# A change to a kernel

A Trainium2 kernel in raw Bass. Each change is traced through the code before it is run; then its result is given, and at the end why.

## The inputs

From the reference program:

~~~python
D_MODEL = 1024
BATCH = 1
SEQ = 512
DEPTH = 1
GRID_W = 64
CTX_LEN = 256
N_MIXERS = 4
D_FF = 4 * D_MODEL
N_MOD = 6
EPS = 1e-6
CONV_W = 3
HG_HEAD_DIM = 128
HG_HEADS = D_MODEL // HG_HEAD_DIM
HG_CHUNK = 32
S5_GROUP = 16
S5_GROUPS = D_MODEL // S5_GROUP
S5_STATE = 64
S5_DT_MIN = 1e-3
S5_DT_MAX = 1e-1
NA_HEADS = 16
NA_HEAD_DIM = D_MODEL // NA_HEADS
NA_ROWS = 8
NA_COLS = 16
NA_STRIP = 2 * NA_COLS
DEPTH_2 = 2
N_ATTN_HEADS = 8
HEAD_DIM = D_MODEL // 16
ATTN_DIM = N_ATTN_HEADS * HEAD_DIM
Q_BLOCK = 128
FORGET_BIAS_MEAN = 3.0
POOL_WINDOWS = (2, 4, 8, 16)
N_POOL_GROUPS = len(POOL_WINDOWS)
POOL_GROUP_DIM = D_MODEL // 8
POOL_DIM = N_POOL_GROUPS * POOL_GROUP_DIM
EVEN_IN_DIM = 3 * ATTN_DIM + N_ATTN_HEADS + POOL_DIM
EVEN_MIX_DIM = ATTN_DIM + POOL_DIM
CONV_DIM = D_MODEL
CONV_WIDTH = 31
D_FF_2 = 2816
FFN_CONV_WIDTH = 3
N_EVEN = (DEPTH_2 + 1) // 2
N_ODD = DEPTH_2 // 2
_drawn_inputs = setup_inputs
def setup_inputs(seed=0):
    out = dict(first_inputs(seed))
    for name, value in second_inputs(seed + 1).items():
        if name != "x":
            out[name + "_2"] = value
    return out
def setup_inputs(seed=0):
    import zlib
    import numpy as np
    out = dict(_drawn_inputs(seed))
    spreads = {}
    factors = {'norm_gains': 3.136,
     'even_q_norm_g_2': 6.268,
     'even_k_norm_g_2': 4.957,
     'odd_dw_b_2': 3.386,
     'odd_ln_b_2': 6.951,
     'ffn_conv_b_2': 3.341,
     'odd_norm_g_2': 3.405,
     'odd_ln_g_2': 3.218}
    for name, (base, spread) in spreads.items():
        noise = np.random.default_rng([zlib.crc32(name.encode()), seed]).standard_normal(out[name].shape)
        drawn = base * np.exp(spread * noise) if base else spread * noise
        out[name] = jnp.asarray(drawn.astype(out[name].dtype))
    for name, factor in factors.items():
        out[name] = (out[name] * factor).astype(out[name].dtype)
    return out
~~~

## The kernel

This version passes the check below. Parts that the changes do not touch are left out, as marked.

~~~python
from contextlib import ExitStack
import concourse.bass as bass
from concourse import mybir
F32 = mybir.dt.float32
F32R = mybir.dt.float32r
ALU = mybir.AluOpType
ACT = mybir.ActivationFunctionType
AX = mybir.AxisListType
ds = bass.ds
P = 128
T = 512
TB = T // P
D = 1024
DC = D // P
# ... lines 15 to 31 left out
UW = 256
# ... lines 33 to 35 left out
U_EVEN = U_MLP + 32
U_EOUT = U_EVEN + 8
U_PW1 = U_EOUT + 4 + 34
# ... lines 39 to 57 left out
S_EPS, S_BF, S_CS, S_MOD, S_DUMP = 0, 1, 2, 10, 58
# ... lines 59 to 66 left out
def halves(u, n):
    return u * 2 + (n - 2 * FIRST)
# ... lines 69 to 84 left out
def roots(stat, half=1):
# ... lines 86 to 97 left out
def program(nc, i, out):
    ctx = ExitStack()
    with ctx:
        base = (nc.sbuf_base + 63) // 64 * 64
        def at(name, kib, shape, dt=F32):
            return nc.alloc_sbuf_tensor_at(name, shape, dt, offset=base + int(kib * 1024))
        def sem(name):
            return ctx.enter_context(nc.semaphore(name))
# ... lines 106 to 113 left out
        WH_3 = at("WH_3", 64, [P, 8, UW], F32R)
        WL_3 = at("WL_3", 72, [P, 8, UW], F32R)
# ... lines 116 to 118 left out
        RAW = at("RAW", 80, [P, 2, 8, UW])
        WH = at("WH", 96, [P, 2, 8, UW], F32R)
        WL = at("WL", 112, [P, 2, 8, UW], F32R)
        Y = at("Y", 128, [P, DC, T])
        XROW = at("XROW", 128, [P, TB, D])
        ARAW_2 = at("ARAW_2", 156.5, [P, 2, 8, UW])
# ... lines 125 to 138 left out
        ARAW = at("ARAW", 172.5, [P, 2, 8, UW])
# ... lines 140 to 146 left out
        PRD = at("PRD", 64, [P, RING, T])
        SQS = at("SQS", 76, [P, T])
        WP = at("WP", 184.625, [P, 4, P])
# ... lines 150 to 155 stand in the diff
        PR = at("PR", 180.625, [P, 2, T])
        PT = at("PT", 188.625, [P, 2, T])
        TA = at("TA", 188.5, [P, 2, T])
# ... lines 159 to 178 left out
        def sc_(k, n=1):
            return small[:, k:k + n]
        s_raw = [sem("unit_loaded_even"), sem("unit_loaded_odd")]
        s_gate = [sem("gate_columns_loaded_even"), sem("gate_columns_loaded_odd")]
        s_hi, s_lo = sem("half_unit_hi"), sem("half_unit_lo")
        s_raw0 = [None] + [sem(f"first_pieces_loaded_{i}") for i in range(1, 4)]
        s_hi0, s_lo0 = sem("first_piece_hi"), sem("first_piece_lo")
        s_mm, s_ev = sem("unit_multiplied"), sem("unit_banks_emptied")
# ... lines 187 to 207 left out
        sp_g = sem("unscaled_split_hi")
        s_rt, s_rc, s_vr = sem("root_turned"), sem("root_columns"), sem("last_v_rows")
        s_pn, e_g = sem("postnorm_scaled"), sem("logit_scaled")
# ... lines 211 to 217 stand in the diff
        e_u, e_w = sem("pool_input"), sem("window_step")
        s_wp, e_mx, s_pm, e_ph = sem("pool_w"), sem("pool_mixed"), sem("pool_product"), sem("pool_hi")
        q_p, q_h, q_l = (sem("qk_" + x) for x in ("scaled", "hi", "lo"))
# ... lines 221 to 246 left out
        def first_unit(u, i):
            k = slice(2 * i, 2 * i + 2)
            if u < 2:
                return RAW[:, 1 - u, k, :], WH[:, 1 - u, k, :], WL[:, 1 - u, k, :]
            return RAW_3[:, k, :], WH_3[:, k, :], WL_3[:, k, :]
        def wview(name, layer=0):
            return i[name][layer].rearrange("(k p) n -> p k n", p=P)
        @block.sync
        def _(sp):
            def load(u, j, w, c0, k0=0, kn=8):
                if isinstance(u, int) and u < FIRST + 2:
                    sp.wait_ge(s_lo0, pieces(3, u - FIRST))
                else:
                    sp.wait_ge(s_lo, halves(u - 2, 2))
                sp.dma_start(RAW[:, j, 0:kn, :], w[:, k0:k0 + kn, ds(c0, UW)]).then_inc(s_raw[j], 16)
            def load_mod(a):
                if a == 9:
                    sp.wait_ge(s_ap, 3)
                else:
                    sp.wait_ge(s_ad, 3 if a == 8 else a - 5)
                sp.dma_start(ARAW[:, a % 2], ada[:, :, a * UW:a * UW + UW]).then_inc(s_ar[a % 2], 16)
            def load_first_mod(i, part):
                a = (4 + i, i)[part]
                if i >= 2:
                    sp.wait_ge((s_ad, s_ap)[part], i - 1)
                dst, done = ((ARAW, s_ar), (ARAW_2, s_ar2))[i % 2]
                sp.dma_start(dst[:, part], ada[:, :, a * UW:a * UW + UW]).then_inc(done[part], 16)
# ... lines 274 to 280 left out
            def rows(name, ap, n):
                t, r = ROWS[name]
                sp.dma_start(VROW[r:r + n, t, :], ap).then_inc(s_vin if t else s_vin0, 16)
# ... lines 284 to 291 left out
            for b in range(TB):
                sp.dma_start(XROW[:, b, :], i["x"][0, b * P:b * P + P, :]).then_inc(s_xin[b], 16)
# ... lines 294 to 319 left out
            sp.dma_start(small[0:8, S_BF:S_BF + 1], i["even_b_f_2"].rearrange("a h -> h a")).then_inc(s_vin2, 16)
# ... lines 321 to 334 left out
            for g in range(4):
                if g == 3:
                    sp.wait_ge(s_ad, 20)
                    sp.dma_start(FRAW[:, :, :], ein[:, :, 1536:1536 + P]).then_inc(s_fw, 16)
                    sp.dma_start(WP[:, :, :], i["even_w_pool_2"][0].rearrange("g c d -> c g d")).then_inc(s_wp, 16)
# ... lines 340 to 349 left out
            eout = wview("even_w_out_2")
            def load_head(h):
                slot, tile, rows = h % SLOTS, h // 2, slice(h % 2 * DH, h % 2 * DH + DH)
                part, place = slot // 2, slot % 2
                sp.wait_ge(q_l, (3, 4, 7, 8)[tile])
                if h == 0:
                    sp.wait_ge(e_c, 13)
                    sp.wait_ge(s_zero, 3)
                if h == 2:
                    sp.wait_ge(s_mm, U_EVEN + 8)
                if h >= SLOTS:
                    sp.wait_ge(a_s, 4 * (h - SLOTS) + 4)
                for dst, src in ((QHL[part][0:DH, place, :], QKH[rows, tile, :]),
# ... lines 363 to 369 left out
                    sp.dma_start(dst.bitcast(F32), src.bitcast(F32)).then_inc(s_hd[slot], 16)
                if 2 <= h < SLOTS:
                    for dst, src in ((QR[1][DH + 2:DH + 4, place, :], QR[0][DH + 2:DH + 4, place, :]),
                                     (KR[1][DH:DH + 2, place, :], KR[0][DH:DH + 2, place, :])):
                        sp.dma_start(dst.bitcast(F32), src.bitcast(F32)).then_inc(s_hd[slot], 16)
            load(U_EOUT, 0, eout, 0)
            load_head(0)
            load_head(1)
            load(U_EOUT + 1, 1, eout, UW)
            load_head(2)
            load_head(3)
            load_head(4)
            load_head(5)
            load(U_EOUT + 2, 0, eout, 2 * UW)
# ... lines 384 to 405 stand in the diff
            with sp.Fori(0, 2) as it:
                for j in range(2):
                    load(it * 2 + (U_PW2 + j), j, pw2, it * (2 * UW) + j * UW)
            feed_forward(1)
            rows_out = out[0].rearrange("(b p) d -> p b d", p=P)
            for n in range(3):
                sp.wait_ge(s_yc, 2 * n + 4)
                sp.dma_start(rows_out[:, :, n * UW:n * UW + UW], XROW[:, :, n * UW:n * UW + UW]).then_inc(s_out, 16)
            for b in range(TB):
                sp.wait_ge(s_ya, b + 1)
                sp.dma_start(out[0, b * P:b * P + P, 3 * UW:D], XROW[:, b, 3 * UW:D]).then_inc(s_out, 16)
            sp.wait_ge(s_out, 16 * (3 + TB))
        @block.gpsimd
        def _(pool):
            for m, v in ((IDENT, 0.0), (ONES, 1.0), (BD, 0.0), (MASK, 0.0)):
                pool.memset(m[:, :].bitcast(F32), v).then_inc(s_const0, 1)
            pool.memset(sc_(S_EPS), EPS).then_inc(s_const, 1)
# ... lines 423 to 436 left out
            pool.tensor_tensor(SHP[:, :, :], ARAW[:, 1, :, P:UW], sc_(S_CS, 8)[:, :, None].to_broadcast([P, 8, P]), ALU.mult
                               ).then_inc(s_sh, 1)
            for n, half in enumerate((4, 2, 1)):
# ... lines 440 to 454 left out
            pool.wait_ge(s_mm, U_MLP + 32)
# ... lines 456 to 478 left out
            def add_scaled(n):
                for k in range(1, TAPS_ADD[n]):
                    before = added_tap(n, k)
                    if n < DC - 2 and k == ADDS_AHEAD[n] + 1:
                        pool.wait_ge(s_lo, halves(U_PW1 + n + 3, 2))
# ... lines 484 to 512 left out
        def _(act):
            def hi_half(u, j, half, kn=8):
                if half == 0:
                    act.wait_ge(s_mm, u - 2 if isinstance(u, int) and u < FIRST + 2 else u - 1)
                    act.wait_ge(s_raw[j], u * 8 - (16, 8)[j])
                    if isinstance(u, int) and U_PW1 <= u < U_PW2:
                        act.wait_ge(s_gate[j], (u - U_PW1 - j) * 8 + 16)
                a, b = (0, 4) if half == 0 else (4, kn)
                act.activation(WH[:, j, a:b, :], RAW[:, j, a:b, :], ACT.Copy).then_inc(s_hi, 1)
# ... lines 522 to 532 left out
            def rms(stat, scale, bank=ST_BANK):
                act.wait_ge(s_ss, roots(stat))
                act.activation(R[:, :], PS_[:, bank, :], ACT.Ln, bias=sc_(S_EPS), scale=scale).then_inc(s_ln, 1)
                act.wait_ge(s_ln, roots(stat))
                act.activation(R[:, :], R[:, :], ACT.Exp, scale=-0.5).then_inc(s_r, 1)
            def split_shift(m, gs, sh, chunks=range(DC)):
                for c in chunks:
# ... lines 540 to 543 left out
                    act.activation(XH[:, c, :], TF[:, c % 2, :], ACT.Copy).then_inc(sp_h, 1)
            def first_hi(i, units=range(FIRST)):
                for u in units:
# ... lines 547 to 551 left out
                    act.activation(hi, raw, ACT.Copy).then_inc(s_hi0, 1)
            def root_of_rows():
# ... lines 554 to 561 left out
                act.activation(sc_(S_RR, TB), sc_(S_RS, TB), ACT.Ln, bias=sc_(S_EPS), scale=1.0 / D).then_inc(s_ln, 1)
# ... lines 563 to 566 left out
                for b in range(TB):
                    act.activation(TF[:, 1, b * P:b * P + P], IDENT[:, :].bitcast(F32), ACT.Copy, scale=sc_(S_RR + b)
# ... lines 569 to 574 left out
            def half_rms(half):
                n = roots(ST_X3, half)
                act.wait_ge(s_ss, n)
                act.activation(R[:, tokens(half)], PS_[:, HALF_BANKS[half], 0:TH], ACT.Ln, bias=sc_(S_EPS), scale=1.0 / D
                               ).then_inc(s_ln, 1)
                act.wait_ge(s_ln, n)
                act.activation(R[:, tokens(half)], R[:, tokens(half)], ACT.Exp, scale=-0.5).then_inc(s_r, 1)
            def split_half_pair(half, p):
                act.wait_ge(sp_t, 16 + 4 * half + p + 1)
# ... lines 584 to 589 stand in the diff
            act.wait_ge(s_ve, 1)
            act.activation(sc_(S_CS, 8), col("c", 0, 8), ACT.Silu).then_inc(s_cs, 1)
            act.preload_act_table_set(LN_EXP)
# ... lines 593 to 604 left out
            for u in range(12):
                v = split_in(u)
                if v is not None:
                    hi_half(v, v % 2, 0)
                step = u // 3
                if u % 3 == 1:
                    for c in range(2):
                        n = 2 * step + c
                        act.wait_ge(c_z, n + 1)
                        act.activation(TA[:, c, :], ZP[:, c, 1:T + 1], ACT.Copy, scale=col("sc_conv", 8 + n)
                                       ).then_inc(c_t, 1)
                if v is not None:
                    hi_half(v, v % 2, 1)
                if u == 2:
                    act.wait_ge(s_vt, 3)
                if u % 3 == 2:
                    for c in range(2):
                        n = 2 * step + c
                        act.wait_ge(c_g, n + 1)
                        act.activation(HH[:, n, :], TA[:, c, :], ACT.Copy).then_inc(c_h, 1)
# ... lines 625 to 667 left out
            act.wait_ge(s_fw, 16)
            act.activation(FH[:, :, :], FRAW[:, :, :], ACT.Copy).then_inc(s_fh, 1)
# ... lines 670 to 688 left out
            def tile_squares(m):
# ... lines 690 to 692 left out
                for n in (m, m + 1):
# ... lines 694 to 696 left out
                    act.activation(SQH[:, n % 2, :], SQT[:, QK_TILES[n], :], ACT.Copy).then_inc(e_hi, 1)
# ... lines 698 to 705 left out
            def scaled_hi(m):
                for n in (m, m + 1):
                    act.wait_ge(q_p, n + 1)
                    act.activation(QKH[:, QK_TILES[n], :], QK[:, QK_TILES[n], :], ACT.Copy).then_inc(q_h, 1)
            act.activation(BDR[:, :], BD[:, :], ACT.Copy).then_inc(e_bd, 1)
# ... lines 711 to 718 left out
            def turned_exponentials(k):
# ... lines 720 to 723 left out
                act.activation(PT[:, k % 2, 0:n], PS_[:, 4 + k % 2, 0:n], ACT.Copy).then_inc(a_tc, 1)
# ... lines 725 to 729 left out
            for s in range(4 * HEADS + 2):
                if s == 2:
                    act.wait_ge(s_rc, 1)
                    act.wait_ge(s_mm, U_EVEN + 8)
# ... lines 734 to 749 left out
            for c in range(4):
                act.wait_ge(a_ot, 4 * c + 4)
                act.activation(HH[:, c, :], PS_[:, 4 + c, :], ACT.Copy).then_inc(a_h, 1)
# ... lines 753 to 763 left out
            for u in range(U_EOUT, U_EOUT + 4):
                out_window(ST_F0, u, 2 * (u - U_EOUT), "ffn_norm", 0)
            rms(ST_F0, 1.0 / D)
            def turned_copy(nth, n):
                b = nth % 2 * 2
                act.wait_ge(s_yt, nth + 1)
                act.activation(XROW[:, b:b + 2, n * UW:n * UW + UW],
                               PS_[:, TURN_BANKS[nth % 4], :].rearrange("p (b n) -> p b n", b=2), ACT.Copy
                               ).then_inc(s_yc, 1)
            def feed_forward(layer, next_stat):
                u = U_FFN[layer]
                t0 = 4 * 11 * layer
                act.preload_act_table_set(SILU)
                for first, steps, kn in GROUPS:
                    with act.Fori(0, steps) as it:
                        for j, half in ((0, 0), (1, NG)):
                            hi_half(it * 2 + (u + 2 + j), j, 0)
                            for c in range(2):
# ... lines 782 to 785 left out
                                act.activation(TA[:, c, :], ZP[:, c, 2:T + 2], ACT.Identity,
                                               scale=col(f"fw{layer}2", it * 2 + (half + 2 * first + c)),
                                               bias=col(f"fb{layer}", it * 2 + (half + 2 * first + c))).then_inc(f_t, 1)
                            hi_half(it * 2 + (u + 2 + j), j, 1)
                            for c in range(2):
# ... lines 791 to 793 left out
                                else:
                                    act.wait_ge(f_p, it * 2 + (t0 // 2 + 2 * first + c + 1))
                                    act.activation(HH[:, ds(it * 2 + c, 1), :], TF[:, c:c + 1, :], ACT.Copy).then_inc(f_h, 1)
                    u += 2 * steps
                    last = first + steps == 11
                    if not last:
                        with act.Fori(0, 2) as it:
# ... lines 801 to 806 stand in the diff
                        else:
                            for half in range(2):
                                turned_copy(half, 3)
                        for v in range(u, u + (2 if next_stat is not None else 4)):
                            if v + 2 < U_END:
                                hi_half(v + 2, v % 2, 0)
                                hi_half(v + 2, v % 2, 1)
                            if next_stat is not None:
                                for c in range(2):
                                    n = 2 * (v - u) + c
# ... lines 817 to 826 stand in the diff
            split_half_pair(0, 1)
            square_half_pair(1)
            split_half_pair(0, 2)
# ... lines 830 to 838 stand in the diff
            def square_chunk(n):
                if n < 2:
                    act.wait_ge(g_z, n + 1)
# ... lines 842 to 848 left out
            def diagonals(n):
                if n >= 3:
                    act.wait_ge(g_m, n - 2)
                for k in range(TAPS_PE[n]):
                    act.activation(DG[:, n % 2, k, :], IDENT[:, :].bitcast(F32), ACT.Copy,
                                   scale=col("dw_w0", 8 * (TAPS - TAPS_PE[n] + k) + n)).then_inc(g_d, 1)
            for n in range(DC):
                j, single = n % 2, n == DC - 1
                if n == 2:
                    act.wait_ge(g_x, 1)
                    act.activation(C0H[:, :], CV[:, 0, :], ACT.Copy).then_inc(g_0, 1)
                act.wait_ge(s_mm, U_PW1 + n + 1)
                if n >= 2:
                    act.wait_ge(g_u, n - 1)
                act.activation(TF[:, j, :], PS_[:, 2 * j + 1, :], ACT.Sigmoid).then_inc(g_s, 1)
                if single:
# ... lines 865 to 872 stand in the diff
                    act.activation(PIVOT[:, :], PS_[:, TAP_BANKS[0][0], :], ACT.Copy).then_inc(g_c, 1)
                act.wait_ge(g_u, n + 1)
                for k in range(TAPS_ADD[n]):
# ... lines 876 to 878 left out
                    act.activation(PRD[:, before % RING, :] if k else CP[:, n, :], UPAD[:, n, tap:tap + T], ACT.Copy,
                                   scale=col("dw_w0", 8 * tap + n)).then_inc(g_p, 1)
                if single:
                    hi_half(U_PW1 + n + 2, j, 0)
                    hi_half(U_PW1 + n + 2, j, 1)
# ... lines 884 to 887 left out
                elif n == 5:
                    square_chunk(2)
                    square_chunk(3)
                elif n == 6:
# ... lines 892 to 897 left out
            act.activation(R[:, :], R[:, :], ACT.Ln, bias=sc_(S_EPS)).then_inc(n_l, 1)
# ... lines 899 to 901 left out
            for c in range(DC):
# ... lines 903 to 908 left out
                act.activation(HH[:, c, :], TF[:, c % 2, :], ACT.Copy).then_inc(n_h, 1)
# ... lines 910 to 918 left out
        def _(dve):
            tt, stt = dve.tensor_tensor, dve.scalar_tensor_tensor
            def lo_half(u, j, half, kn=8):
                dve.wait_ge(s_hi, halves(u, half + 1))
                a, b = (0, 4) if half == 0 else (4, kn)
                tt(WL[:, j, a:b, :], RAW[:, j, a:b, :], WH[:, j, a:b, :].bitcast(F32), ALU.subtract).then_inc(s_lo, 1)
# ... lines 925 to 952 left out
            def split(m, gs=None, gain=None, k=0):
# ... lines 954 to 958 left out
                for c in range(DC):
                    dve.wait_ge(sp_h, 8 * m + c + 1)
                    if gain is None:
                        tt(XL[:, c, :], TF[:, c % 2, :], XH[:, c, :].bitcast(F32), ALU.subtract).then_inc(s_x, 1)
                    else:
                        stt(XL[:, c, :], TA[:, c % 2, :], col(gain, k + c), XH[:, c, :].bitcast(F32), ALU.mult,
                            ALU.subtract).then_inc(s_x, 1)
# ... lines 966 to 969 left out
            def add_half_pair(half):
                if half == 0:
                    dve.wait_ge(h_mm, 2)
                else:
                    dve.wait_ge(s_mm, U_PW1)
                x = X[:, 6:8, tokens(half)]
                tt(x, PS_[:, 2 + half, :].rearrange("p (c t) -> p c t", c=2), x, ALU.add).then_inc(s_xu, 1)
                if half == 1:
                    dve.wait_ge(s_xu, 8 * ST_X3 + 8)
                    dve.tensor_copy(sc_(S_DUMP), sc_(S_EPS)).then_inc(s_ev, 1)
# ... lines 980 to 988 left out
            def lo_half_pair(half, p):
                for c in (2 * p, 2 * p + 1):
                    dve.wait_ge(sp_h, 16 + 8 * half + c + 1)
                    stt(XL[:, c, tokens(half)], TA[:, p % 2, in_pair(c)], col("odd_norm", c),
                        XH[:, c, tokens(half)].bitcast(F32), ALU.mult, ALU.subtract).then_inc((h_x, s_x)[half], 1)
# ... lines 994 to 1019 left out
            def residual_window(u, j, n, stat=None, dst=X, first=False, prep=True, gain=None, k=0):
                dve.wait_ge(s_mm, u + 1)
                for c in range(2):
# ... lines 1023 to 1027 left out
                    elif c == 1:
                        ins.then_inc(s_ev, 1)
                if stat is not None:
                    dve.wait_ge(s_xu, 8 * stat + n + 2)
                    dve.tensor_copy(sc_(S_DUMP), sc_(S_EPS)).then_inc(s_ev, 1)
# ... lines 1033 to 1222 left out
            for g in range(4):
                with dve.Fori(0, 2) as it:
                    for j in range(2):
# ... lines 1226 to 1230 left out
                        dve.tensor_copy(sc_(S_DUMP), sc_(S_EPS)).then_inc(s_ev, 1)
# ... lines 1232 to 1244 left out
            dve.wait_ge(s_fh, 1)
            tt(FL[:, :, :], FRAW[:, :, :], FH[:, :, :].bitcast(F32), ALU.subtract).then_inc(s_fl, 1)
# ... lines 1247 to 1253 left out
            dve.wait_ge(s_f, 1)
# ... lines 1255 to 1257 left out
            def log_decays():
                dve.wait_ge(e_a, 3)
                stt(TF[0:8, 1, :], CA[:, 1, 0:T], 0.0, CA[:, 0, 0:T], ALU.min, ALU.subtract).then_inc(e_c, 1)
# ... lines 1261 to 1275 left out
            def scaled_lo(m):
                for n in (m, m + 1):
                    t = QK_TILES[n]
                    dve.wait_ge(q_h, n + 1)
                    tt(QKL[:, t, :], QK[:, t, :], QKH[:, t, :].bitcast(F32), ALU.subtract).then_inc(q_l, 1)
            for p in range(8):
# ... lines 1282 to 1284 left out
                else:
                    dve.wait_ge(s_mm, u + 1)
                if p < 2:
# ... lines 1288 to 1291 left out
                    dve.tensor_copy(sc_(S_DUMP), sc_(S_EPS)).then_inc(s_ev, 1)
                    if p == 0:
                        log_decays()
                elif p < 6:
# ... lines 1296 to 1299 left out
                    dve.tensor_copy(sc_(S_DUMP), sc_(S_EPS)).then_inc(s_ev, 1)
                else:
# ... lines 1302 to 1309 left out
                    ins.then_inc(s_ev, 1)
# ... lines 1311 to 1327 left out
                if p == 2:
                    dve.wait_ge(s_f, 1)
# ... lines 1330 to 1334 left out
                    tt(CRB[:, 1, :], CA[:, 1, 256:256 + T], CRB[:, 0, :].bitcast(F32), ALU.subtract).then_inc(e_c, 1)
# ... lines 1336 to 1342 left out
            for s in range(4 * HEADS + 4):
# ... lines 1344 to 1358 left out
                if s % 4 == 0 and 12 <= s < 28:
                    g = s // 4 - 3
                    dve.wait_ge(e_ph, g + 1)
                    stt(HLP[:, POOL_TILES[g], :], PS_[:, POOL_BANK, :], col("pool_scale", g),
                        HHP[:, POOL_TILES[g], :].bitcast(F32), ALU.mult, ALU.subtract).then_inc(s_x, 1)
            for c in range(4):
                dve.wait_ge(a_h, c + 1)
                tt(HL[:, c, :], PS_[:, 4 + c, :], HH[:, c, :].bitcast(F32), ALU.subtract).then_inc(s_x, 1)
# ... lines 1367 to 1369 left out
            def feed_forward(layer, next_stat):
# ... lines 1371 to 1373 left out
                dve.wait_ge(s_r, roots((ST_F0, ST_F1)[layer]))
                for first, steps, kn in GROUPS:
                    with dve.Fori(0, steps) as it:
                        for j, half in ((0, 0), (1, NG)):
                            dve.wait_ge(s_mm, it * 2 + (u + 1 + j))
# ... lines 1379 to 1383 left out
                            lo_half(it * 2 + (u + 2 + j), j, 0)
                            dve.wait_ge(f_z, z + 2)
                            dve.tensor_copy(sc_(S_DUMP), sc_(S_EPS)).then_inc(s_ev, 1)
                            for tap in (1, 0):
                                for c in range(2):
# ... lines 1389 to 1393 left out
                                    stt(TA[:, c, :], ZP[:, c, tap:tap + T],
                                        col(f"fw{layer}{tap}", it * 2 + (half + 2 * first + c)), TA[:, c, :],
# ... lines 1396 to 1401 left out
                            lo_half(it * 2 + (u + 2 + j), j, 1)
                            if j == 1:
                                for c in range(2):
                                    n = it * 2 + c
                                    dve.wait_ge(f_h, it * 2 + (t0 // 2 + 2 * first + c + 1))
                                    tt(HL[:, ds(n, 1), :], TF[:, c:c + 1, :], HH[:, ds(n, 1), :].bitcast(F32),
                                       ALU.subtract).then_inc(s_h, 1)
                    u += 2 * steps
                    if first + steps < 11:
# ... lines 1411 to 1416 stand in the diff
                        for v in range(u, u + (2 if next_stat is not None else 3)):
                            residual_window(v, v % 2, 2 * (v - u), next_stat, prep=v + 2 < U_END)
# ... lines 1419 to 1427 stand in the diff
            add_half_pair(1)
            lo_half_pair(0, 1)
            scale_half_pair(0, 2)
# ... lines 1431 to 1435 left out
            lo_half_pair(1, 0)
            scale_half_pair(1, 2)
            lo_half_pair(1, 1)
# ... lines 1439 to 1446 stand in the diff
                dve.wait_ge(s_mm, U_PW1 + n + 1)
                dve.wait_ge(g_s, n + 1)
# ... lines 1449 to 1455 stand in the diff
                done, single = sum(TAPS_DVE[:n]), n == DC - 1
                a, b = (PS_[:, bank, :] for bank in TAP_BANKS[n % 2])
                for tap in range(TAPS_DVE[n]):
# ... lines 1459 to 1471 left out
                    elif tap >= 2:
# ... lines 1473 to 1486 left out
            lo_half(U_PW2 + 1, 1, 0)
            lo_half(U_PW2 + 1, 1, 1)
            dve.wait_ge(n_s, DC - POOL_SUMS - 1)
            dve.wait_ge(n_d, 1)
            stt(R[:, :], PS_[:, SQUARE_BANK, :], 1.0 / D, TF[:, 0, :], ALU.mult, ALU.subtract).then_inc(n_v, 1)
# ... lines 1492 to 1504 left out
            for c in range(DC):
# ... lines 1506 to 1508 left out
                tt(HL[:, c, :], TF[:, c % 2, :], HH[:, c, :].bitcast(F32), ALU.subtract).then_inc(s_x, 1)
# ... lines 1510 to 1516 left out
            for b in range(TB):
                dve.wait_ge(s_yr, b + 1)
                tt(XROW[:, b, 3 * UW:D], PS_[:, LAST_BANKS[b], 0:UW], XROW[:, b, 3 * UW:D], ALU.add).then_inc(s_ya, 1)
        @block.tensor
        def _(pe):
            def product(u, j, mh, ml, kn=8, ready=None, base_=0, stat=None):
                pe.wait_ge(s_ev, u - 1)
                for k in range(kn):
                    if k == 0 or k == 4:
                        pe.wait_ge(s_lo, halves(u, k // 4 + 1))
# ... lines 1527 to 1529 left out
                    for c in range(2):
                        wh, wl = (w[:, j, k, c * P:c * P + P] for w in (WH, WL))
# ... lines 1532 to 1535 left out
                mm.then_inc(s_mm, 1)
            def first_chunk(u, units, mh, ml, base_, s_hi_chunk, hi):
                pe.wait_ge(s_hi_chunk, hi)
                for j in units:
                    pe.wait_ge(s_lo, halves(u + j, 1))
                    for c in range(2):
                        wh, wl = (w[:, j, 0, c * P:c * P + P] for w in (WH, WL))
# ... lines 1543 to 1548 left out
            def two_units(u, mh, ml, base_, s_hi_chunk, hi):
                pe.wait_ge(s_ev, u)
                first_chunk(u, (0, 1), mh, ml, base_, s_hi_chunk, hi)
                for first, last, units in ((1, 5, (0, 1)), (5, 8, (0,)), (5, 8, (1,))):
                    for k in range(first, last):
                        pe.wait_ge(s_x, base_ + k + 1)
                        for j in units:
                            if k == 4:
                                pe.wait_ge(s_lo, halves(u + j, 2))
                            for c in range(2):
                                wh, wl = (w[:, j, k, c * P:c * P + P] for w in (WH, WL))
# ... lines 1560 to 1563 left out
                    if last == 8:
                        mm.then_inc(s_mm, 1)
# ... lines 1566 to 1626 left out
            def first_product(u, k):
                raw, hi, lo = first_unit(u, k // 2)
                mm = None
                for c in range(2):
                    wh, wl = (w[:, k % 2, c * P:c * P + P] for w in (hi, lo))
# ... lines 1632 to 1757 left out
            for k in range(8):
# ... lines 1759 to 1765 left out
                else:
# ... lines 1767 to 1774 left out
                    for c in range(2):
                        wh, wl = (w[:, 0, k, c * P:c * P + P] for w in (WH, WL))
# ... lines 1777 to 1839 left out
            def out_part(u, n, c):
# ... lines 1841 to 1845 left out
                wh, wl = (w[:, j, 4 + n, c * P:c * P + P] for w in (WH, WL))
# ... lines 1847 to 1886 left out
            def out_chunk(u, n):
# ... lines 1888 to 1892 left out
                if n == 0:
                    pe.wait_ge(s_lo, halves(u, 2))
                    if u >= U_EOUT + 2:
                        pe.wait_ge(s_ev, u - 1)
                pe.wait_ge(s_x, 24 + n + 1)
                for c in range(2):
                    wh, wl = (w[:, j, k, c * P:c * P + P] for w in (WH, WL))
# ... lines 1900 to 1903 left out
                if n == 7:
                    mm.then_inc(s_mm, 1)
# ... lines 1906 to 1919 left out
            def first_two(u, base_, kn):
                for k0, k1, j in ((0, 4, 0), (0, 4, 1), (4, kn, 0), (4, kn, 1)):
                    if k0 == 0:
                        pe.wait_ge(s_ev, u + j - 1)
                    pe.wait_ge(s_lo, halves(u + j, k0 // 4 + 1))
                    for k in range(k0, k1):
                        pe.wait_ge(s_h, base_ + k + 1)
                        for c in range(2):
                            wh, wl = (w[:, j, k, c * P:c * P + P] for w in (WH, WL))
# ... lines 1929 to 1932 left out
                    if k1 == kn:
                        mm.then_inc(s_mm, 1)
# ... lines 1935 to 1957 left out
            def half_product(u, half, base_, kn, parts=(0, 1)):
                j = u % 2
                if half == 0:
                    pe.wait_ge(s_ev, u - 1)
                for c in parts:
                    for k in range(kn):
                        if half == 0 and c == 0:
                            if k in (0, 4):
                                pe.wait_ge(s_lo, halves(u, k // 4 + 1))
                            pe.wait_ge(s_h, base_ + k + 1)
                        wh, wl = (w[:, j, k, c * P:c * P + P] for w in (WH, WL))
# ... lines 1969 to 1972 left out
                    if c == 1:
                        mm.then_inc(s_mm if half else h_mm, 1)
# ... lines 1975 to 1989 left out
            def last_columns(u, base_, kn):
                pe.wait_ge(s_ev, u - 6)
                turned(0, 3)
                first_two(u, base_, kn)
                pe.wait_ge(s_ev, u + 1)
                turned(2, 0)
                product(u + 2, u % 2, HH, HL, kn, s_h, base_)
                pe.wait_ge(s_ev, u + 2)
# ... lines 1998 to 2000 left out
                pe.wait_ge(s_lo, halves(u + 3, 2))
                for b in range(TB):
                    if b == 2:
                        pe.wait_ge(s_ev, u + 3)
# ... lines 2005 to 2032 left out
            def taps(n):
# ... lines 2034 to 2048 left out
                mm.then_inc(g_m, 1)
                if n == DC - 1:
                    pe.wait_ge(s_ev, U_PW2 - 1)
                    keep_busy(1, 0)
# ... lines 2053 to 2065 stand in the diff
                            mm = pe.matmul(o, wl, XH[:, k, tokens(half)], start=False, stop=(k == 7))
                        if half == 0 and k == 1:
                            half_sum(1)
                mm.then_inc(s_mm, 1)
            def unit_with_taps(n):
# ... lines 2071 to 2077 stand in the diff
                        pe.matmul(PS_[:, TAP_BANKS[0][0], :], MASK[:, :], C0H[:, :], start=True, stop=True).then_inc(g_n, 1)
                    if k == 4 and n >= 2:
# ... lines 2080 to 2086 stand in the diff
                        mm = pe.matmul(o, wl, XH[:, k, :], start=False, stop=(k == 7))
                mm.then_inc(s_mm, 1)
            first_unit_by_halves()
            pe.wait_ge(g_k, 1)
# ... lines 2091 to 2099 left out
_INS = ["x", "c", "ada_w", "ada_b", "norm_gains", "mlp_w_in", "mlp_w_out", "sc_w_in", "sc_conv", "sc_w_out",
        "even_norm_g_2", "even_w_in_2", "even_b_f_2", "even_q_norm_g_2", "even_k_norm_g_2", "even_w_pool_2",
        "even_pool_scale_2", "even_w_out_2", "odd_norm_g_2", "odd_w_pw1_2", "odd_dw_w_2", "odd_dw_b_2",
        "odd_ln_g_2", "odd_ln_b_2", "odd_w_pw2_2", "ffn_norm_g_2", "ffn_w_up_2", "ffn_conv_w_2",
# ... lines 2104 to 2118 left out
~~~

## The check

Each version is built for the chip and then run in the instruction-level simulator with its race detector on. The run must end, and the outputs must be finite and agree with the reference within bounds. A version can fail by a data race, a semaphore race, a deadlock, NaN or inf, wrong values, a read of memory that it has not written, or a refusal by the build. The simulator fills memory that was never written with NaN and refuses most reads of bytes that still belong to an earlier tile. The race detector takes semaphore waits and drains, with what follows from them, as order. Queue order serves between TensorE's matmuls and transposes, except in the row-tile case below; on another engine it does not order a compute instruction's write after an earlier compute instruction's read, whatever the distance. It also counts as data races, when nothing orders them, two engines on one PSUM bank and 32-partition quadrant, reads included; two matmuls from different row tiles of one tiling mode into one bank and quadrant; and two Pool instructions in which different Q7 cores both read or both write the same 16 partitions, the cores being counted from each operand's start partition. A wait on an engine's compute instruction covers its earlier compute instructions. Most reads of SBUF or PSUM bytes last written under another tensor's name are refused, padding included.

## Change 1, to the kernel above

~~~diff
--- before.py
+++ after.py
@@ -150,6 +150,9 @@
         QKH = at("QKH", 148.5, [P, 8, T], F32R)
         QKL = at("QKL", 128, [P, 8, T], F32R)
         QHL = [at("QHL_0", 172.625, [P, 2, T], F32R), at("QHL_1", 24, [P, 2, T], F32R)]
+        RAWX = at("RAWX", 172.625, [P, 8, UW])
+        WHX = [at("WHX_0", 128, [P, 8, UW], F32R), at("WHX_1", 148.5, [P, 8, UW], F32R)]
+        WLX = [at("WLX_0", 136, [P, 8, UW], F32R), at("WLX_1", 156.5, [P, 8, UW], F32R)]
         KHH = [at("KHH_0", 176.625, [P, 2, T], F32R), at("KHH_1", 28, [P, 2, T], F32R)]
         QR = [at("QR_0", 48, [DH + 4, 2, T], F32R), at("QR_1", 32, [DH + 4, 2, T], F32R)]
         KR = [at("KR_0", 52, [DH + 4, 2, T], F32R), at("KR_1", 36, [DH + 4, 2, T], F32R)]
@@ -211,7 +214,7 @@
         c_z, c_t, c_y, c_g, c_h = (sem("gconv_" + x) for x in ("cv", "centre", "taps", "gated", "hi"))
         m_r, m_f, m_h = (sem("mlp_" + x) for x in ("relu", "squared", "hi"))
         f_z, f_t, f_y, f_s, f_p, f_h = (sem("ffn_" + x) for x in ("z", "centre", "taps", "silu", "product", "hi"))
-        s_fw, s_fh, s_fl, s_f = sem("forget_w"), sem("forget_w_hi"), sem("forget_w_lo"), sem("forget_logits")
+        s_fw, s_fh, s_fl, s_f = sem("ahead_w"), sem("ahead_w_hi"), sem("ahead_w_lo"), sem("forget_logits")
         e_f, e_a, e_c = sem("logit_biased"), sem("logit_act"), sem("cumsum_step")
         e_q, e_sq, s_hn, e_ln, e_r = (sem("qk_" + x) for x in ("chunk", "squared", "head_sum", "ln", "rms"))
         e_hi, e_lo, e_bd = sem("qk_square_hi"), sem("qk_square_lo"), sem("head_ones_rounded")
@@ -384,22 +387,33 @@
             load_head(6)
             load(U_EOUT + 3, 1, eout, 3 * UW)
             load_head(7)
+            pw1, pw2 = wview("odd_w_pw1_2"), wview("odd_w_pw2_2")
+            pw1 = pw1.rearrange("p k (h n) -> p k h n", h=2)
+            def first_conf_unit(n):
+                if n == 0:
+                    sp.wait_ge(s_mm, U_EOUT + 4)
+                else:
+                    sp.wait_ge(s_fl, 3)
+                for h in range(2):
+                    sp.dma_start(RAWX[:, :, h * P:h * P + P], pw1[:, :, h, n * P:n * P + P]).then_inc(s_fw, 16)
             def feed_forward(layer):
                 up, down = wview("ffn_w_up_2", layer), wview("ffn_w_down_2", layer)
                 u = U_FFN[layer]
+                if layer == 0:
+                    first_conf_unit(0)
                 for first, steps, kn in GROUPS:
                     with sp.Fori(0, steps) as it:
                         load(it * 2 + u, 0, up, it * UW + first * UW)
                         load(it * 2 + (u + 1), 1, up, it * UW + (F2 + first * UW))
+                    if layer == 0 and first == 4:
+                        first_conf_unit(1)
                     u += 2 * steps
                     with sp.Fori(0, 2) as it:
                         for j in range(2):
                             load(it * 2 + (u + j), j, down, it * (2 * UW) + j * UW, 2 * first, kn)
                     u += 4
             feed_forward(0)
-            pw1, pw2 = wview("odd_w_pw1_2"), wview("odd_w_pw2_2")
-            pw1 = pw1.rearrange("p k (h n) -> p k h n", h=2)
-            for n in range(DC):
+            for n in range(2, DC):
                 sp.wait_ge(s_lo, halves(U_PW1 + n - 2, 2))
                 sp.dma_start(RAW[:, n % 2, :, 0:P], pw1[:, :, 0, n * P:n * P + P]).then_inc(s_raw[n % 2], 16)
                 sp.dma_start(RAW[:, n % 2, :, P:UW], pw1[:, :, 1, n * P:n * P + P]).then_inc(s_gate[n % 2], 16)
@@ -584,6 +598,13 @@
                 for c in (2 * p, 2 * p + 1):
                     act.activation(XH[:, c, tokens(half)], TA[:, p % 2, in_pair(c)], ACT.Copy, scale=col("odd_norm", c)
                                    ).then_inc(sp_h, 1)
+            def early_hi(n, half):
+                u, j = U_PW1 + n, n % 2
+                act.wait_ge(s_mm, u - 3)
+                act.wait_ge(s_raw[j], u * 8 - (16, 8)[j])
+                act.wait_ge(s_gate[j], (n - j) * 8 + 16)
+                a, b = (0, 4) if half == 0 else (4, 8)
+                act.activation(WH[:, j, a:b, :], RAW[:, j, a:b, :], ACT.Copy).then_inc(s_hi, 1)
             def split_unscaled(stat, c, gain, k):
                 act.wait_ge(s_xu, 8 * stat + c + 1)
                 act.activation(XH[:, c, :], X[:, c, :], ACT.Copy, scale=col(gain, k + c)).then_inc(sp_g, 1)
@@ -801,6 +822,11 @@
                             for j in range(2):
                                 hi_half(it * 2 + (u + 2 + j), j, 0)
                                 hi_half(it * 2 + (u + 2 + j), j, 1)
+                        if layer == 0:
+                            n = first // 4
+                            act.wait_ge(s_fw, 48 + 32 * n)
+                            for k in (slice(0, 4), slice(4, 8)):
+                                act.activation(WHX[n][:, k, :], RAWX[:, k, :], ACT.Copy).then_inc(s_fh, 1)
                     else:
                         if next_stat is not None:
                             act.preload_act_table_set(LN_EXP)
@@ -817,10 +843,8 @@
                                     square(next_stat, n, X[:, n, :])
                     u += 4
             feed_forward(0, ST_X3)
-            hi_half(U_PW1, 0, 0)
             square(ST_X3, 4, X[:, 4, :])
             square(ST_X3, 5, X[:, 5, :])
-            hi_half(U_PW1, 0, 1)
             square_half_pair(0)
             half_rms(0)
             split_half_pair(0, 0)
@@ -830,9 +854,9 @@
             half_rms(1)
             split_half_pair(0, 3)
             split_half_pair(1, 0)
-            hi_half(U_PW1 + 1, 1, 0)
+            early_hi(2, 0)
             split_half_pair(1, 1)
-            hi_half(U_PW1 + 1, 1, 1)
+            early_hi(2, 1)
             split_half_pair(1, 2)
             split_half_pair(1, 3)
             act.preload_act_table_set(SIGMOID)
@@ -865,8 +889,12 @@
                     diagonals(n)
                     square_chunk(5)
                 else:
-                    hi_half(U_PW1 + n + 2, j, 0)
-                    hi_half(U_PW1 + n + 2, j, 1)
+                    if n == 0:
+                        early_hi(3, 0)
+                        early_hi(3, 1)
+                    elif n >= 2:
+                        hi_half(U_PW1 + n + 2, j, 0)
+                        hi_half(U_PW1 + n + 2, j, 1)
                     diagonals(n)
                 if n == 2:
                     act.wait_ge(g_n, 1)
@@ -1411,6 +1439,12 @@
                         with dve.Fori(0, 2) as it:
                             for j in range(2):
                                 residual_window(it * 2 + (u + j), j, it * 4 + 2 * j)
+                        if layer == 0:
+                            n = first // 4
+                            for half, k in enumerate((slice(0, 4), slice(4, 8))):
+                                dve.wait_ge(s_fh, 2 * n + half + 2)
+                                tt(WLX[n][:, k, :], RAWX[:, k, :], WHX[n][:, k, :].bitcast(F32), ALU.subtract
+                                   ).then_inc(s_fl, 1)
                     else:
                         if next_stat is not None:
                             clear_sum(next_stat)
@@ -1419,9 +1453,10 @@
                     u += 4
             feed_forward(0, ST_X3)
             residual_window(U_PW1 - 2, 0, 4, ST_X3, prep=False)
-            lo_half(U_PW1, 0, 0)
+            for sems in ((s_raw[0], 16), (s_raw[1], 16), (s_gate[0], 16), (s_gate[1], 16), (s_hi, 4), (s_lo, 4)):
+                dve.wait_ge(s_lo, halves(U_PW1, 0))
+                dve.tensor_copy(sc_(S_DUMP), sc_(S_EPS)).then_inc(*sems)
             add_half_pair(0)
-            lo_half(U_PW1, 0, 1)
             scale_half_pair(0, 0)
             scale_half_pair(0, 1)
             lo_half_pair(0, 0)
@@ -1439,8 +1474,9 @@
             scale_half_pair(1, 3)
             lo_half_pair(1, 2)
             lo_half_pair(1, 3)
-            lo_half(U_PW1 + 1, 1, 0)
-            lo_half(U_PW1 + 1, 1, 1)
+            lo_half(U_PW1 + 2, 0, 0)
+            lo_half(U_PW1 + 2, 0, 1)
+            dve.wait_ge(s_mm, U_PW1 + 1)
             dve.memset(UPAD[:, :, 0:PADU], 0.0).then_inc(s_zero, 1)
             def pw1_window(n):
                 j = n % 2
@@ -1449,7 +1485,10 @@
                 tt(UPAD[:, n, PADU:], PS_[:, 2 * j, :], TF[:, j, :], ALU.mult).then_inc(g_u, 1)
                 dve.wait_ge(g_u, n + 1)
                 dve.tensor_copy(sc_(S_DUMP), sc_(S_EPS)).then_inc(s_ev, 1)
-                if n < DC - 1:
+                if n == 0:
+                    lo_half(U_PW1 + 3, 1, 0)
+                    lo_half(U_PW1 + 3, 1, 1)
+                elif 2 <= n < DC - 1:
                     lo_half(U_PW1 + n + 2, j, 0)
                     lo_half(U_PW1 + n + 2, j, 1)
             def taps(n):
@@ -2053,13 +2092,12 @@
             def first_unit_by_halves():
                 for half in range(2):
                     for k in range(8):
-                        if half == 0 and k in (0, 4):
-                            if k == 0:
-                                pe.wait_ge(s_ev, U_PW1 - 1)
-                            pe.wait_ge(s_lo, halves(U_PW1, k // 4 + 1))
+                        if half == 0 and k == 0:
+                            pe.wait_ge(s_ev, U_PW1 - 1)
+                            pe.wait_ge(s_fl, 3)
                         pe.wait_ge(*((h_x, k + 1), (s_x, 40 + k + 1))[half])
                         for c in range(2):
-                            wh, wl = (w[:, 0, k, c * P:c * P + P] for w in (WH, WL))
+                            wh, wl = (w[:, k, c * P:c * P + P] for w in (WHX[0], WLX[0]))
                             o = PS_[:, c, tokens(half)]
                             pe.matmul(o, wh, XH[:, k, tokens(half)], start=(k == 0), stop=False)
                             pe.matmul(o, wh, XL[:, k, tokens(half)], start=False, stop=False)
@@ -2071,7 +2109,9 @@
                 u, j = U_PW1 + n, n % 2
                 pe.wait_ge(s_ev, u - 1)
                 for k in range(8):
-                    if k == 0 or k == 4:
+                    if n == 1 and k == 0:
+                        pe.wait_ge(s_fl, 5)
+                    if n > 1 and k % 4 == 0:
                         pe.wait_ge(s_lo, halves(u, k // 4 + 1))
                     if k == 2 and n == 3:
                         pe.wait_ge(g_0, 1)
@@ -2080,7 +2120,7 @@
                         taps(n - 1)
                     pe.wait_ge(s_x, 40 + k + 1)
                     for c in range(2):
-                        wh, wl = (w[:, j, k, c * P:c * P + P] for w in (WH, WL))
+                        wh, wl = (w[:, k, c * P:c * P + P] for w in ((WHX[1], WLX[1]) if n == 1 else (WH[:, j], WL[:, j])))
                         o = PS_[:, 2 * j + c, :]
                         pe.matmul(o, wh, XH[:, k, :], start=(k == 0), stop=False)
                         pe.matmul(o, wh, XL[:, k, :], start=False, stop=False)
~~~

### Trace

1. The diff in order.
 - New SBUF names: RAWX (172.625), WHX_0/WLX_0 (128, 136), WHX_1/WLX_1 (148.5, 156.5), each [P, 8, 256], 8 KiB.
 - s_fw, s_fh and s_fl are renamed.
 - SP: `first_conf_unit` loads PW1 units 0 and 1 into RAWX; the ordinary PW1 loads start at n = 2.
 - ACT: `early_hi` is added; WHX copies follow groups 0 and 4 of layer 0; `hi_half` of U_PW1 and U_PW1+1 goes away, and units +2 and +3 are rounded earlier.
 - DVE: WLX subtractions; six `tensor_copy` to S_DUMP raising s_raw, s_gate, s_hi, s_lo; moved `lo_half`; a wait before the UPAD memset.
 - PE: units 0 and 1 read WHX/WLX behind s_fl 3 and 5.

2. Space. RAWX spans 172.625 to 180.625, exactly QHL_0 (4 KiB) plus KHH_0 (4 KiB); PR starts at 180.625. WHX_0 and WLX_0 span 128 to 144, the range of QKL, Y and XROW. WHX_1 and WLX_1 span 148.5 to 164.5, the range of QKH. Are the old readers finished? `sp.wait_ge(s_mm, U_EOUT + 4)` stands before the first RAWX DMA, and the attention's score matmuls precede the output units on PE. ACT writes WHX only after s_fw 48, so it inherits that order. Layouts at lines 125 to 138 are left out, so an overlap with a hidden tensor cannot be judged.

3. s_fw. FRAW gives 16. Unit 0 adds two DMAs: 48. Unit 1 adds two: 80. ACT waits `48 + 32 * n`: 48, 80. s_fh: 1 from FH, then 2, 3, then 4, 5; DVE waits `2 * n + half + 2`: 2, 3, 4, 5. s_fl: 1, then 3, then 5; PE waits 3 and 5. Can RAWX be overwritten too early? Unit 1's DMA waits s_fl 3, which follows DVE's reads and, through s_fh 3, ACT's reads. Closed.

4. Deadlock over group 4? SP issues all of that group's up loads, then waits s_fl 3. DVE raises it after group 0's residual windows, before any `lo_half` belonging to group 4's own loop. ACT asks for s_fw 80 after that group's down units; SP issues those DMAs before the group's down loads. No cycle.

5. Unit counts. FF0 has 12 + 12 + 10 = 34 units, matching U_PW1. After `lo_half` of U_PW1-1, s_lo is halves(U_PW1, 0). The last dummy adds 4, giving halves(U_PW1 + 2, 0). s_hi also gets 4, each s_raw 16, each s_gate 16. For n = 2 SP waits halves(U_PW1, 2), and for n = 3 halves(U_PW1 + 1, 2); both pass after the jump. `early_hi(2)` needs s_raw[0] at (U_PW1+2)*8-16, one dummy plus one real load, and s_gate[0] at 32: 16 dummy, 16 real. n = 3 is the same with j = 1. The values agree.

6. Can those waits be met by the wrong increment? SP loads units 2 and 3 only after the sixth dummy, whose completion covers the five before it. ACT rounds only after the loads, so its s_hi follows the dummy s_hi. Earlier ACT waits and s_hi increments precede DVE's last real s_lo. No semaphore race appears.

7. WH reuse. `early_hi(2)` waits s_mm U_PW1-1, so unit U_PW1-2, the last reader of slot 0, is done. `early_hi(3)` waits U_PW1, so unit U_PW1-1 has left slot 1. DVE's `lo_half` follows through s_hi and thereby has the same order for WL. At n = 2 `hi_half` takes unit 4, at n = 6 unit 8, at n = 7 unit 9; DVE has unit 2 before the memset, unit 3 in window 0, and units 4 to 8 in windows 2 to 6. None is missing or doubled.

8. UPAD now waits s_mm U_PW1+1 ahead of the memset. PE's unit 0 needs s_x and s_fl only, both raised by earlier DVE instructions. This does not hang.

9. The six dumps as memory accesses. Each reads S_EPS (column 0) and writes S_DUMP (column 58). The only wait before each is `dve.wait_ge(s_lo, halves(U_PW1, 0))`. Is the second write ordered after the first? That s_lo value came from `lo_half` of U_PW1-1, before the first dump. Dump 1 raises s_raw[0], which DVE never waits on; dumps 2 to 5 likewise. Even the first follows the dump of `residual_window(U_PW1 - 2...)`, which raises s_ev, with, in the printed lines, no wait covering it.

10. Do the printed older dumps differ? In `pw1_window`, `dve.wait_ge(g_u, n + 1)` covers an instruction issued after the previous dump. In `residual_window` the s_xu wait does so, in `feed_forward` the f_z wait, in `add_half_pair` the s_xu wait. Each chains its write behind the last one by semaphore. The new loop has no such chain.

11. Does queue order close it? The check grants queue order to TensorE only and counts semaphore waits and drains as order. The Trainium skill's VectorE page calls the per-op DRAIN a start-to-start gap and not a data-visibility fence, so it is not an explicit drain that orders memory. Six writes to the same four bytes per partition have nothing between them that the stated rules accept. Whether the detector reports write against write on one engine is the residual doubt, since the stated example is a write after a read.

12. The dump value is never used, so numbers would stay right. Increments of 16 and 4 from DVE are unusual; the skill states that DMA semaphores rise by 16 and compute ones by 1, with no printed refusal of others. Ranking: the unchained S_DUMP writes occur on every schedule and come first; hidden overlays at 128 to 164.5 are second. Forecast: a data race on S_DUMP, with a real chance that only counts matter and it passes.

Verdict before the run: it fails with a data race (chance of passing: 45 in 100).

### Result

The version failed with a data race.

~~~text
RaceCondition: Single-core race (core 0)
WRITE(small_125) without proper synchronization with prior op WRITE(small_125) which is DVE instruction #1116, but this WRITE is only synchronized with DVE instructions through #1114.
Prior Instruction I-6619 : DVE TensorCopy out=[dt.float32@small_125_set+58:[[136, 128], [1, 1]]] in=[dt.float32@small_125_set:[[136, 128], [1, 1]]]  update:S[unit_loaded_even]+=16
Current Instruction I-6621 : DVE TensorCopy out=[dt.float32@small_125_set+58:[[136, 128], [1, 1]]] in=[dt.float32@small_125_set:[[136, 128], [1, 1]]]  update:S[unit_loaded_odd]+=16
~~~

## Trying a fix

Step 9 found this fault: I-6619, raising `unit_loaded_even`, is dump 1 and DVE #1116; I-6621, raising `unit_loaded_odd`, is dump 2, ordered only through #1114. Each dump needs a wait on its predecessor's own count, and step 9's earlier `residual_window` dump likewise needs `s_ev`.

~~~diff
--- before.py
+++ after.py
@@ -1454,7 +1454,11 @@
             feed_forward(0, ST_X3)
             residual_window(U_PW1 - 2, 0, 4, ST_X3, prep=False)
-            for sems in ((s_raw[0], 16), (s_raw[1], 16), (s_gate[0], 16), (s_gate[1], 16), (s_hi, 4), (s_lo, 4)):
-                dve.wait_ge(s_lo, halves(U_PW1, 0))
-                dve.tensor_copy(sc_(S_DUMP), sc_(S_EPS)).then_inc(*sems)
+            dve.wait_ge(s_lo, halves(U_PW1, 0))
+            dve.wait_ge(s_ev, U_PW1 - 1)
+            for done, step, total in ((s_raw[0], 16, U_PW1 * 8 - 16), (s_raw[1], 16, U_PW1 * 8),
+                                      (s_gate[0], 16, 16), (s_gate[1], 16, 16),
+                                      (s_hi, 4, halves(U_PW1 + 2, 0)), (s_lo, 4, halves(U_PW1 + 2, 0))):
+                dve.tensor_copy(sc_(S_DUMP), sc_(S_EPS)).then_inc(done, step)
+                dve.wait_ge(done, total)
             add_half_pair(0)
             scale_half_pair(0, 0)
~~~

Every dump now waits for the count that its predecessor completes, so the writes are chained. The totals follow the consumers' formulas: `U_PW1 * 8 - 16` and `U_PW1 * 8` for the raw slots, 16 for each gate, and `halves(U_PW1 + 2, 0)` for both halves. A total set too high would hang. SP adds to these counts only after dump 6. The greater risk is a hidden overlay under `WHX` or `WLX` that the first race concealed. Chance of passing: 70 in 100.

The patched version passed the check.

The run confirms that the six dumps are now chained; the patched version was not run on a chip. It adds more order than the message asks for. "likewise needs `s_ev`" is not borne out: the failing run stopped at dump 2, not dump 1. The last `s_lo` wait is also spare, since `add_half_pair(1)` waits on `s_xu` before its dump. All of the change stays.

## Why change 1 failed

The rule comes from the check text and the message: a vector-engine write must be ordered after an earlier write to the same bytes by a semaphore wait or a drain; queue position does not serve. Before the change, each dump whose wait is also printed followed a wait on newer work, such as `s_xu` or `g_u`; the waits of the others stand in left-out lines.

On a chip the six copies put the same EPS value into a column that no printed line reads, so either landing order leaves the same bytes. By the code only the checker objects.

The trace in hindsight. The forecast was right. Step 9 decided it, with steps 10 and 11, by noting that the unchanged s_lo value cannot order one dump after another.

One suggestion of step 9 is not borne out: that even the first dump is unordered; it found "no wait covering it" in the printed lines only. The failing run went past dump 1 and stopped at dump 2. The printed code shows no wait that orders dump 1 after the residual dump, and the message does not name that pair; the order must come from left-out lines. The patched version adds an s_ev wait at that place, so its pass does not settle the point.

Step 9 is also wrong to put dump 5 among those whose semaphore DVE never waits on: it raises s_hi, on which `lo_half` waits. No such wait stands between the dumps, so the forecast is untouched.

Step 8 is wrong to say that PE's unit 0 needs s_x and s_fl only: `first_unit_by_halves` also waits `s_ev, U_PW1 - 1` and, for its first half, h_x. Its conclusion that the new wait does not hang still holds, as the patched version keeps that wait.

Step 10's f_z chain rested partly on left-out lines, as did step 2's unseen overlays.

The recounts hold: s_fw 48 and 80, s_fl 3 and 5, 34 units, s_gate 32, and the jump of 4. The result settles that an unordered write against write on the vector engine is reported. The patched version clears the hidden overlays and the 16 and 4 increments in the simulator.

To carry over. When a change adds several vector-engine copies into one scratch column only to raise semaphores, check that between each two copies stands a drain, or a wait that can be met only after the previous copy has finished, by its own increment or by that of a later instruction on the engine; a threshold already reached before the first copy orders none of them.
